# A change to a kernel

A Trainium2 kernel in raw Bass. Each change is traced through the code before it is run; then its result is given, and at the end why.

## The inputs

From the reference program:

~~~python
D_MODEL = 2048
BATCH = 1
SEQ = 512
DEPTH = 2
CHUNK = 64
EPS = 1e-6
NUM_BUCKETS = 32
MAX_DISTANCE = 1024
N_ATTN_HEADS = 16
A_HEADS = N_ATTN_HEADS
A_KV_HEADS = 4
A_HEAD_DIM = D_MODEL // 32
A_WIDTH = A_HEADS * A_HEAD_DIM
A_KV_WIDTH = A_KV_HEADS * A_HEAD_DIM
A_WINDOW = 128
B_HEADS = 4
B_QK_DIM = D_MODEL // 16
B_V_DIM = D_MODEL // 8
B_QK_WIDTH = B_HEADS * B_QK_DIM
B_V_WIDTH = B_HEADS * B_V_DIM
B_CONV = 4
C_HEADS = N_ATTN_HEADS
C_HEAD_DIM = D_MODEL // 16
C_WIDTH = C_HEADS * C_HEAD_DIM
C_LATENT = D_MODEL // 4
C_IDX_HEADS = 8
C_IDX_DIM = D_MODEL // 32
C_TOPK_MAX = 256
C_QUERY_BLOCK = 128
EVEN_WIDTHS = (A_WIDTH, A_KV_WIDTH, A_KV_WIDTH, A_WIDTH,
               B_QK_WIDTH, B_QK_WIDTH, B_V_WIDTH, B_HEADS, B_HEADS, B_V_WIDTH, B_V_WIDTH)
EVEN_IN = sum(EVEN_WIDTHS)
EVEN_OUT = A_WIDTH + B_V_WIDTH
ODD_WIDTHS = (C_WIDTH, C_LATENT, C_IDX_HEADS * C_IDX_DIM, C_IDX_DIM, C_IDX_HEADS, C_WIDTH)
ODD_IN = sum(ODD_WIDTHS)
def setup_inputs(seed: int = 0) -> dict:
    key = jax.random.key(seed)
    ks = jax.random.split(key, 24)
    ne = (DEPTH + 1) // 2
    no = DEPTH // 2
    f32 = jnp.float32
    def nrm(k, shape, scale):
        return jax.random.normal(k, shape, f32) * scale
    def gain(k, shape):
        return 1.0 + 0.02 * jax.random.normal(k, shape, f32)
    return {
        'x': nrm(ks[0], (BATCH, SEQ, D_MODEL), 1.0),
        'rel_bias': nrm(ks[1], (NUM_BUCKETS, N_ATTN_HEADS), 0.3),
        'norm_even': gain(ks[2], (ne, D_MODEL)),
        'w_in_even': nrm(ks[3], (ne, D_MODEL, EVEN_IN), D_MODEL ** -0.5),
        'a_q_norm': gain(ks[4], (ne, A_HEAD_DIM)),
        'a_k_norm': gain(ks[5], (ne, A_HEAD_DIM)),
        'a_sinks': nrm(ks[6], (ne, A_HEADS), 0.5),
        'b_conv_w': nrm(ks[7], (ne, B_CONV, 2 * B_QK_WIDTH), B_CONV ** -0.5),
        'b_conv_b': nrm(ks[8], (ne, 2 * B_QK_WIDTH), 0.02),
        'b_i_bias': nrm(ks[9], (ne, B_HEADS), 0.1),
        'b_f_bias': jnp.linspace(3.0, 6.0, B_HEADS, dtype=f32)[None, :] + nrm(ks[10], (ne, B_HEADS), 0.1),
        'b_out_norm': gain(ks[11], (ne, B_V_WIDTH)),
        'w_out_even': nrm(ks[12], (ne, EVEN_OUT, D_MODEL), EVEN_OUT ** -0.5),
        'norm_odd': gain(ks[13], (no, D_MODEL)),
        'w_in_odd': nrm(ks[14], (no, D_MODEL, ODD_IN), D_MODEL ** -0.5),
        'c_kv_norm': gain(ks[15], (no, C_LATENT)),
        'c_w_uk': nrm(ks[16], (no, C_LATENT, C_HEAD_DIM), C_LATENT ** -0.5),
        'c_w_uv': nrm(ks[17], (no, C_HEADS, C_LATENT, C_HEAD_DIM), C_LATENT ** -0.5),
        'c_q_norm': gain(ks[18], (no, C_HEAD_DIM)),
        'c_k_norm': gain(ks[19], (no, C_HEAD_DIM)),
        'w_out_odd': nrm(ks[20], (no, C_WIDTH, D_MODEL), C_WIDTH ** -0.5),
    }
def setup_inputs(seed=0):
    import zlib
    import numpy as np
    out = dict(_drawn_inputs(seed))
    spreads = {}
    factors = {'norm_even': 4.534,
     'a_q_norm': 8.0,
     'a_k_norm': 8.0,
     'a_sinks': 8.0,
     'b_conv_b': 8.0,
     'b_i_bias': 200.0,
     'b_out_norm': 7.924,
     'norm_odd': 4.739,
     'c_kv_norm': 8.0,
     'c_q_norm': 8.0,
     'c_k_norm': 8.0}
    for name, (base, spread) in spreads.items():
        noise = np.random.default_rng([zlib.crc32(name.encode()), seed]).standard_normal(out[name].shape)
        drawn = base * np.exp(spread * noise) if base else spread * noise
        out[name] = __import__('jax').numpy.asarray(drawn.astype(out[name].dtype))
    for name, factor in factors.items():
        out[name] = (out[name] * factor).astype(out[name].dtype)
    return out
~~~

## The kernel

This version passes the check below. Parts that the changes do not touch are left out, as marked.

~~~python
from contextlib import ExitStack
import numpy as np
import concourse.bass as bass
from concourse import mybir
F32 = mybir.dt.float32
F32R = mybir.dt.float32r
BF16 = mybir.dt.bfloat16
BYTES = {F32: 4, F32R: 4, BF16: 2}
ALU = mybir.AluOpType
ACT = mybir.ActivationFunctionType
AX = mybir.AxisListType.X
P = 128
D = 2048
T = 512
KT = D // P
TT = T // P
# ... lines 17 to 22 stand in the diff
FUTURE = -1e38
A_DIM, A_PAIRS, A_KV = 64, 8, 4
M_HEADS, M_QK, M_V = 4, 128, 256
C_HEADS, C_DIM, C_LAT, C_IH, C_ID, TOPK = 16, 128, 512, 8, 64, 128
# ... lines 27 to 31 left out
E0 = M0 + 8 * M_HEADS
IKW = E0 + KT
IQ0 = IKW + 1
# ... lines 35 to 38 left out
F0 = O0 + 2 * C_HEADS
# ... lines 40 to 57 left out
NREL = 640
NBUCKET = 32
class Panel:
    def __init__(self, base, j=0, per=0):
        self.n = base + per * j
        self.slot = base % 2
        self.fills = base // 2 + (per // 2) * j + 1
        self.primed = not isinstance(self.n, int) or self.n >= 2
class OwnSteps:
    def __init__(self, eng, sem):
        self.eng, self.sem, self.base, self.k = eng, sem, 0, 0
    def mark(self, ins):
        ins.then_inc(self.sem, 1)
        self.k += 1
    def settle(self):
        self.eng.wait_ge(self.sem, self.base + self.k)
    def link(self, ins):
        self.mark(ins)
        self.settle()
# ... lines 77 to 84 left out
        self.even = even
# ... lines 86 to 99 left out
EVEN, ODD = Unit(True), Unit(False)
def trunk_program(nc, panels, xT, cols_in, const_src, onehot_in, rel_in, wuk_src, outT):
# ... lines 102 to 110 left out
    def zone(start):
        at = [start]
        def place(name, shape, dt=F32):
            size = int(np.prod(shape[1:])) * BYTES[dt]
            t = nc.alloc_sbuf_tensor_at(name, shape, dt, offset=at[0])
            at[0] += -(-size // 32) * 32
            assert at[0] <= nc.sbuf_usable_end, (name, at[0])
            return t
        place.at = at
        return place
# ... lines 121 to 130 left out
    kgain = fixed("kgain", [P, 2])
    nsink = fixed("nsink", [P, 8 * A_PAIRS])
    epsc = fixed("epsc", [P, 1])
# ... lines 134 to 138 left out
    esink = fixed("esink", [P, 8])
    rinv = fixed("rinv", [P, 8])
    iwt = fixed("iwt", [P, TT, C_IH])
# ... lines 142 to 161 stand in the diff
    acol = za("acol", [P, 16])
# ... lines 163 to 171 stand in the diff
    sqx = zone(region)("sqx", [P, 4, T])
    zs = zone(s_at)
    kf = [zs(f"kf{i}", [P, T]) for i in range(2)]
    vf = [zs(f"vf{i}", [P, T]) for i in range(2)]
    ksq = [zs(f"ksq{i}", [P, T]) for i in range(2)]
    krt = zs("krt", [P, T])
    kn = zs("kn", [P, T])
    zs = zone(s_at)
    gi, gf, gu, gb, ga, g1 = (zs(f"g_{x}", [4, T]) for x in "ifuba1")
    zm = zone(region)
    cx = zm("cx", [P, 3 + T])
    cy = zm("cy", [P, T])
# ... lines 184 to 190 stand in the diff
    tho = [zm(f"tho{i}", [P, T]) for i in range(2)]
    G = [zm(f"G{i}", [P, T]) for i in range(2)]
    em = zm("em", [P, T])
    E = zm("E", [P, 1280])
# ... lines 195 to 201 left out
    V = zo("V", [P, TT, C_HEADS * C_DIM])
    kk = zo("kk", [P, T])
    q_c = zo("q_c", [P, T])
    zf_c = zo("zf_c", [P, T])
    s_o = zo.at[0]
# ... lines 207 to 209 left out
    os_c = zo("os_c", [P, T])
    bias_c = zo("bias_c", [P, 1280])
    sq_c = PT_c[:, 0:T]
    mask_c = zo("mask_c", [P, 1280], BF16)
    th_c = os_c
    zq = zone(s_o)
    kfc = zq("kfc", [P, T])
    ksqc = zq("ksqc", [P, T])
# ... lines 218 to 230 stand in the diff
    latf = zx("latf", [P, LT, T])
    sc = zx("sc", [P, 1152])
    wuk = zx("wuk", [P, LT, C_DIM])
    assert zx.at[0] <= xs_at + 4 * KT * T
# ... lines 235 to 240 left out
    SC_AT = {1: 0, 2: 256, 3: 640}
    EOFF = [0, 512, 896, 1152]
# ... lines 243 to 248 left out
    with ExitStack() as ctx:
        B = [ctx.enter_context(nc.psum_tensor(f"B{i}", [P, T], F32)) for i in range(8)]
        def sem(name):
# ... lines 252 to 260 stand in the diff
        (sq_ok, qss_mm, rtq_ok, lg_mm, bias_in, negm_ok, sk_ok, p_ok, pt_mm, pt_ok, pv_mm, os_ok, oT_mm, cat_ok,
         th_ok) = map(sem, ("sq_ok qss_mm rtq_ok lg_mm bias_in negm_ok sk_ok p_ok pt_mm pt_ok pv_mm os_ok oT_mm "
                            "cat_ok th_ok").split())
        (m_par, m_conv, m_cth, m_qk, m_bc, m_st, m_T, m_E, m_sel, m_P, m_vT, m_vA, m_gth, m_num, m_h, m_hsq, m_ss,
         m_rtk, m_cat, m_em) = map(sem, ("m_par m_conv m_cth m_qk m_bc m_st m_T m_E m_sel m_P m_vT m_vA m_gth m_num m_h "
                                   "m_hsq m_ss m_rtk m_cat m_em").split())
        res_in = [sem("res_in0"), sem("res_in1")]
        x1_out = sem("x1_out")
        y_out = [sem("y_out0"), sem("y_out1")]
        (iw_mm, iw_ok, isc_mm, rl_ok, rl_used, rl_used3, lsq_ok, lss_mm, lrt_ok, lat_ok, lath_ok, latl_ok, ck_mm,
         cksq_ok, ckss_mm, ckrt_ok, kk_ok, mask_ok, x1_ss, wuk_in) = map(sem, (
# ... lines 272 to 274 left out
        taken8 = [sem(f"taken8_{r}") for r in range(UNROLL)]
        dve_own, act_own, pool_own = sem("dve_own"), sem("act_own"), sem("pool_own")
        def u_of(u, j):
            return j if u.even else A_PAIRS + j
# ... lines 279 to 282 left out
        def _(sp):
            def load(pn):
                if pn.primed:
                    sp.wait_ge(lo_done, pn.n - 1)
                sp.dma_start(raw[pn.slot][:, :, :].rearrange("p k c -> p (k c)"),
# ... lines 288 to 297 stand in the diff
                load(Panel(1, i, 2))
        @block.gpsimd
        def _(pool):
            own = OwnSteps(pool, pool_own)
            pool.memset(epsc[:, :], EPS).then_inc(setup, 1)
# ... lines 303 to 307 left out
            pool.tensor_tensor(ss4[:, :, :], ss4[:, :, :], sq4[:, :, :], ALU.add).then_inc(x_sqp, 1)
            pool.dma_start(once[:, :], onehot_in).then_inc(tab_in, 16)
            pool.dma_start(rel_sb[:, :], rel_in).then_inc(tab_in, 16)
# ... lines 311 to 321 left out
            def mask_bias_a(unit):
                pool.wait_ge(bias_in, 16 * unit)
                pool.tensor_tensor(bias_a[:, :, :], bias_a[:, :, :], wm[:, :].unsqueeze(1).to_broadcast([P, 2, 256]),
                                   ALU.add).then_inc(bias_ok, 1)
# ... lines 326 to 331 left out
            with pool.Fori(1, M_HEADS + 1) as made:
                pool.wait_ge(cat_ok, A_PAIRS)
                pool.wait_ge(m_E, made)
                for s in range(TT):
                    blk = E[:, EOFF[s]:EOFF[s] + P]
                    last = pool.affine_select(out=blk, in_=blk, pattern=[[1, P]], compare_op=ALU.is_ge, fill=0.0,
# ... lines 338 to 345 stand in the diff
            def load_res(src, m, s):
                pool.dma_start(res[s][:, :], src[bass.ds(m, 1), :, :].rearrange("a p n -> p (a n)"))\
                    .then_inc(res_in[s], 16)
# ... lines 349 to 352 left out
            def even_out(i, last=False):
                for s in range(2):
                    m = 2 * i + s
                    pool.wait_ge(evac_done, E0 + m + 1)
# ... lines 357 to 362 left out
                    add = pool.tensor_tensor(ssum[:, :], ssum[:, :], ptmp[:, :], ALU.add)
# ... lines 364 to 382 left out
            dst = sc[:, SC_AT[t]:SC_AT[t] + T]
# ... lines 384 to 421 left out
        def _(pe):
            def mm(out, lhsT, rhs, start=True, stop=True):
                return nc.tensor.matmul(out, lhsT, rhs, start=start, stop=stop)
# ... lines 425 to 430 left out
            def main_panel(pn, conv=None, between=None, tiles=range(KT)):
                if tiles[0] == 0:
                    pe.wait_ge(lo_done, pn.n + 1)
                    if pn.primed:
                        pe.wait_ge(evac_done, pn.n - 1)
                acc, w1, w2 = B[pn.slot], wh[pn.slot], wl[pn.slot]
                for k in tiles:
                    if between and k in between:
                        between[k]()
                    if conv is not None:
                        wait_tile(conv, k)
                    mm(acc[:, :], w1[:, k, :], hh[:, k, :], k == 0, False)
                    mm(acc[:, :], w1[:, k, :], hl[:, k, :], False, False)
                    last = mm(acc[:, :], w2[:, k, :], hh[:, k, :], False, k == KT - 1)
                if tiles[-1] == KT - 1:
                    last.then_inc(mm_done, 1)
            def transpose4(bank, src, rows_=P):
                for t in range(TT):
                    last = nc.tensor.transpose(bank[:, t * P:t * P + rows_], src[:, t * P:(t + 1) * P],
# ... lines 450 to 469 stand in the diff
                pe.wait_ge(p_ok, u_of(u, j) + 1)
                n = len(u.pv)
                for i, (b, s, _) in enumerate(u.pv):
                    last = nc.tensor.transpose(B[2 + i // 4][:, (i % 4) * P:(i % 4 + 1) * P], S[:, s:s + P], ident)
                    if i % 4 == 3 or i == n - 1:
                        last.then_inc(pt_mm, 1)
            def weighted_values(u, j):
                PT, n = PT_a if u.even else PT_c, len(u.pv)
                for i, (b, _, vt) in enumerate(u.pv):
                    if i % 4 == 0:
                        pe.wait_ge(pt_ok, pt_of(u, j) + i // 4 + 1)
                    if u.even:
                        rhs = vA[:, vt, bass.ds((j // 2) * A_DIM, A_DIM)]
                    else:
                        rhs = V[:, vt, bass.ds(j * C_DIM, C_DIM)]
                    last = mm(B[6][:, b * u.ow:(b + 1) * u.ow], PT[:, i * P:(i + 1) * P], rhs,
                              i == 0 or u.pv[i - 1][0] != b, i == n - 1 or u.pv[i + 1][0] != b)
                last.then_inc(pv_mm, 1)
            def rest_of_unit(u, j):
                return {0: lambda: transpose_weights(u, j), 6: lambda: weighted_values(u, j),
                        12: lambda: outputs(u, j)}
# ... lines 491 to 507 stand in the diff
                    main_panel(Panel(3))
                if p == 0:
                    pe.wait_ge(tab_sb, 1)
                pe.wait_ge(ksq_ok, p + 1)
                mm(B[2 + p][:, :], block1, ksq[p][:, :]).then_inc(kss_mm, 1)
# ... lines 513 to 534 left out
            def head(h, first=False):
# ... lines 536 to 568 left out
                def head_squares():
                    pe.wait_ge(m_hsq, h + 1)
                    for v in range(2):
                        last = mm(B[5][:, :], ones, Tm[:, v * T:(v + 1) * T], v == 0, v == 1)
                    last.then_inc(m_ss, 1)
                main_panel(pn[7], between={2: head_squares})
# ... lines 575 to 581 stand in the diff
                main_panel(Panel(E0 + 1, i, 2))
            main_panel(Panel(IKW), conv=2)
            pe.wait_ge(x1_ss, 1)
            mm(B[7][:, :], ones, ssum[:, :]).then_inc(ss_mm, 1)
            main_panel(Panel(IKW + 1))
            main_panel(Panel(IKW + 2))
            pe.wait_ge(evac_done, IKW + 1)
            pe.wait_ge(ss_rt, 2)
            for t in range(TT):
                last = nc.tensor.transpose(B[7][:, C_IH * t:C_IH * (t + 1)], iwf[:, t * P:(t + 1) * P],
                                           ident[0:C_IH, 0:C_IH])
            last.then_inc(iw_mm, 1)
            main_panel(Panel(IKW + 3))
            main_panel(Panel(IKW + 4))
# ... lines 596 to 608 stand in the diff
                                                    11: lambda: index_scores(c + 1, 1)})
            main_panel(Panel(CKV + 3))
            pe.wait_ge(lsq_ok, LT)
# ... lines 612 to 620 left out
            for g in range(4):
# ... lines 622 to 634 left out
                for t in range(TT):
                    if (g, t) == (1, 3):
                        pe.wait_ge(ckrt_ok, 1)
                    dst = B[4 * (g % 2) + t][:, :]
                    tok = slice(t * P, (t + 1) * P)
# ... lines 640 to 644 left out
            main_panel(Panel(O0 + 1))
            pe.wait_ge(evac_done, O0 + 1)
            pe.wait_ge(kk_ok, 1)
# ... lines 648 to 656 stand in the diff
                main_panel(Panel(F0 + 1, i, 2))
        @block.scalar
        def _(act):
            own = OwnSteps(act, act_own)
            A = nc.scalar.activation
            def split_hi(pn):
                act.wait_ge(raw_in[pn.slot], 16 * pn.fills)
                if pn.primed:
                    act.wait_ge(mm_done, pn.n - 1)
                A(wh[pn.slot][:, :, :], raw[pn.slot][:, :, :], ACT.Copy).then_inc(hi_done, 1)
            def act_hi(k, gain=None):
                A(hh[:, k, :], xs[:, k, :], ACT.Copy, scale=col(gain + k) if gain is not None else 1.0)\
                    .then_inc(h_hi, 1)
            def after_q(u, j, first=False, lookahead=True):
                pn = Panel(A0 if u.even else O0, j, 2)
                act.wait_ge(mm_done, pn.n + 1)
                if not first:
                    move_blocks(u, j - 1)
# ... lines 675 to 682 stand in the diff
            def move_blocks(u, j):
                PT = PT_a if u.even else PT_c
                for i in range(u.banks):
                    act.wait_ge(pt_mm, pt_of(u, j) + i + 1)
                    w = min(T, P * len(u.pv) - i * T)
                    A(PT[:, i * T:i * T + w], B[2 + i][:, 0:w], ACT.Copy).then_inc(pt_ok, 1)
            def after_z(u, j, last=False):
                base = (A0 if u.even else O0) + 1
                S, zf, th = (S_a, zf_a, th_a) if u.even else (S_c, zf_c, th_c)
                n = 8 if u.even else 4
                act.wait_ge(qss_mm, u_of(u, j) + 1)
                A(rtq[:, 0:n], B[6][:, 0:n], ACT.Sqrt, bias=epsc[:, :], scale=u.inv_dim).then_inc(rtq_ok, 1)
# ... lines 695 to 703 stand in the diff
                for b, t, h, w, _, _, s in u.blocks:
                    ins = A(S[:, s:s + w], S[:, s:s + w], ACT.Exp, bias=negm[:, b:b + 1],
                            accum_out=sums[:, b:b + 1])
                if u.even:
                    act.wait_ge(sk_ok, j + 1)
                    ins = A(esink[:, :], sink_arg[:, :], ACT.Exp)
# ... lines 710 to 729 stand in the diff
                A(ksq[p][:, :], kf[p][:, :], ACT.Square).then_inc(ksq_ok, 1)
            for p in range(2):
                split_hi(Panel(4 + p))
                act.wait_ge(kss_mm, p + 1)
                if p:
                    act.wait_ge(kd_ok, 1)
                A(krt[:, :], B[2 + p][:, :], ACT.Sqrt, bias=epsc[:, :], scale=1.0 / A_DIM).then_inc(krt_ok, 1)
# ... lines 737 to 742 stand in the diff
            own.link(A(gu[:, :], gu[:, :], ACT.Exp, scale=-1.0))
            A(gu[:, :], gu[:, :], ACT.Ln, bias=ones[0:4, 0:1]).then_inc(gate_u, 1)
            after_q(EVEN, 0, first=True)
            act.wait_ge(acol_mm, 1)
            A(acol[:, :].rearrange("p (h t) -> p t h", t=TT), B[7][:, 0:16].rearrange("p (t h) -> p t h", t=TT),
              ACT.Copy).then_inc(acol_ok, 1)
# ... lines 749 to 752 left out
            def head(h, first=False, last=False):
# ... lines 754 to 767 left out
                for s in range(TT):
                    c = slice(EOFF[s], EOFF[s] + T - s * P)
                    ins = A(E[:, c], Tm[:, c], ACT.Exp, scale=-1.0)
# ... lines 771 to 781 left out
                A(tho[1][:, :], ogf[:, :], ACT.Tanh, scale=0.5).then_inc(m_gth, 1)
                act.wait_ge(m_h, h + 1)
                for v in range(2):
                    ins = A(Tm[:, v * T:(v + 1) * T], hn[v][:, :], ACT.Square)
                ins.then_inc(m_hsq, 1)
                ahead(6)
                act.wait_ge(evac_done, pn[6].n + 1)
                A(m_th[:, :], ogf[:, :], ACT.Tanh, scale=0.5).then_inc(m_gth, 1)
                act.wait_ge(m_ss, h + 1)
                A(em[:, :], B[5][:, :], ACT.Sqrt, bias=epsc[:, :], scale=1.0 / M_V).then_inc(m_rtk, 1)
                if not last:
# ... lines 793 to 803 stand in the diff
                act.wait_ge(evac_done, pn[7].n + 1)
                A(m_th[:, :], ogf[:, :], ACT.Tanh, scale=0.5).then_inc(m_gth, 1)
            head(0, first=True)
# ... lines 807 to 813 left out
            with act.Fori(0, KT // 2 - 1) as i:
                for s in range(2):
                    act.wait_ge(mm_done, E0 + 2 * i + s + 1)
                    split_hi(Panel(E0 + 2 + s, i, 2))
            split_hi(Panel(IKW))
            act.wait_ge(mm_done, IKW)
            for k in range(KT):
                act.wait_ge(evac_done, E0 + k + 1)
                act_hi(k, G_ODD)
            split_hi(Panel(IKW + 1))
            def ahead(n):
                act.wait_ge(mm_done, n + 1)
# ... lines 826 to 838 stand in the diff
                for h in range(C_IH):
                    act.wait_ge(isc_mm, done + 1)
                    if done >= 2 * C_IH + 4:
                        act.wait_ge(rl_used3, h - 3)
                    elif done >= 4:
                        act.wait_ge(rl_used, done - 3)
                    A(rl[done % 4][:, 0:P * (t + 1)], B[2 + done % 4][:, 0:P * (t + 1)], ACT.Relu,
                      scale=float(C_ID) ** -0.5).then_inc(rl_ok, 1)
# ... lines 847 to 865 left out
            for g in range(4):
                if g == 1:
                    act.wait_ge(ckss_mm, 1)
                    A(krc[:, :], B[7][:, :], ACT.Sqrt, bias=epsc[:, :], scale=1.0 / C_DIM).then_inc(ckrt_ok, 1)
                ahead(U0 + g)
                if g == 0:
                    act.wait_ge(rl_used3, C_IH)
                for t in range(TT):
                    ins = A(V[:, t, g * T:(g + 1) * T], B[4 * (g % 2) + t][:, :], ACT.Copy)
                ins.then_inc(evac_done, 1)
            after_z(ODD, 0)
            with act.Fori(1, C_HEADS - 1) as j:
                after_q(ODD, j)
# ... lines 879 to 888 stand in the diff
            with act.Fori(0, KT // 2 - 1) as i:
                for s in range(2):
                    act.wait_ge(mm_done, F0 + 2 * i + s + 1)
                    split_hi(Panel(F0 + 2 + s, i, 2))
        @block.vector
        def _(dve):
            own = OwnSteps(dve, dve_own)
            V_ = nc.vector
            def split_lo(pn):
                dve.wait_ge(hi_done, pn.n + 1)
                V_.tensor_tensor(wl[pn.slot][:, :, :], raw[pn.slot][:, :, :], wh[pn.slot][:, :, :].bitcast(F32),
                                 ALU.subtract).then_inc(lo_done, 1)
            def evac(pn, out, rows_=slice(0, P), out_rows=None):
                dve.wait_ge(mm_done, pn.n + 1)
                return V_.tensor_tensor(out, B[pn.slot][rows_, :], rstd[rows_, :], ALU.mult)
# ... lines 904 to 910 stand in the diff
                else:
                    ins = V_.scalar_tensor_tensor(hl[:, k, :], xs[:, k, :], col(gain + k), hi, ALU.mult, ALU.subtract)
                ins.then_inc(h_lo, 1)
            def after_q(u, j, first=False):
# ... lines 915 to 925 stand in the diff
                n, OS = u.nb, os_a if u.even else os_c
                dve.wait_ge(p_ok, u_of(u, j) + 1)
                tot = sums
# ... lines 929 to 932 left out
                dve.wait_ge(pv_mm, u_of(u, j) + 1)
                V_.tensor_tensor(OS[:, :].rearrange("p (b d) -> p b d", b=n),
                                 B[6][:, :].rearrange("p (b d) -> p b d", b=n),
                                 rinv[:, 0:n].unsqueeze(2).to_broadcast([P, n, u.ow]), ALU.mult).then_inc(os_ok, 1)
# ... lines 937 to 956 stand in the diff
                dve.wait_ge(bias_ok, u_of(u, j) + 1)
                for b, t, h, w, bank, c, s in u.blocks:
                    own.mark(V_.scalar_tensor_tensor(S[:, s:s + w], B[bank][:, c:c + w], rq[:, b:b + 1],
# ... lines 960 to 962 left out
                if u.even:
# ... lines 964 to 969 left out
                    V_.tensor_tensor(sink_arg[:, :], negm[:, :], ns, ALU.subtract).then_inc(sk_ok, 1)
                else:
                    for b, t, h, w, bank, c, s in u.blocks:
                        ins = V_.tensor_reduce(negm[:, b:b + 1], S[:, s:s + w], AX, ALU.max, negate=True)
                    ins.then_inc(negm_ok, 1)
# ... lines 975 to 993 stand in the diff
                V_.tensor_tensor(ss4[:, :, :], ss4[:, :, :], sq[:, :, :], ALU.add).then_inc(x_ss, 1)
                dve.wait_ge(x_ss, c + 1)
            dve.wait_ge(ss_rt, 1)
            own.link(V_.reciprocal(rstd[:, :], krt[:, :]))
            for p in range(2):
                evac(Panel(p), kf[p][:, :]).then_inc(evac_done, 1)
                split_lo(Panel(2 + p))
            for p in range(2):
                evac(Panel(2 + p), vf[p][:, :]).then_inc(evac_done, 1)
# ... lines 1003 to 1012 stand in the diff
            own.mark(evac(Panel(GATES), gi[:, :], slice(0, 4)))
            evac(Panel(GATES), gf[:, :], slice(32, 36)).then_inc(evac_done, 1)
            split_lo(Panel(6))
# ... lines 1016 to 1018 left out
            V_.tensor_scalar(gf[:, :], gf[:, :], cols[0:4, F_BIAS:F_BIAS + 1], None, ALU.add).then_inc(gate_f, 1)
            dve.wait_ge(gate_f, 1)
            dve.wait_ge(gate_u, 1)
            own.link(V_.scalar_tensor_tensor(gf[:, :], gf[:, :], 0.0, gu[:, :], ALU.min, ALU.subtract))
            own.link(V_.tensor_tensor_scan(gb[:, :], g1[:, :], gf[:, :], 0.0, ALU.mult, ALU.add))
            V_.tensor_tensor(ga[:, :], gi[:, :], gb[:, :], ALU.subtract).then_inc(gate_a, 1)
            dve.wait_ge(gate_a, 1)
            own.link(V_.tensor_tensor_scan(rows[:, 0, :], ga[:, :], ga[:, :], 0.0, ALU.max, ALU.max))
            V_.tensor_tensor(rows[:, 1, :], gb[:, :], rows[:, 0, :], ALU.add).then_inc(gate_a, 1)
            after_q(EVEN, 0, first=True)
            dve.wait_ge(acol_mm, 1)
            after_z(EVEN, 0, first=True)
            with dve.Fori(1, A_PAIRS) as j:
                own.enter(j, 1, EVEN_STEPS)
                after_q(EVEN, j)
                after_z(EVEN, j)
            own.leave(A_PAIRS - 1)
            def head(h, first=False, last=False):
# ... lines 1037 to 1041 left out
                V_.tensor_copy(selcur[:, :], const[0:4, bass.ds(IDENT + h, 1)].to_broadcast([4, P])).then_inc(m_par, 1)
# ... lines 1043 to 1045 left out
                for u, dst in ((0, qs), (1, ks)):
# ... lines 1047 to 1053 left out
                    for tap in range(3):
                        ins = V_.scalar_tensor_tensor(cy[:, :], cx[:, tap:tap + T], hp[:, 4 * u + tap:4 * u + tap + 1],
# ... lines 1056 to 1064 left out
                for s in range(TT):
                    ins = V_.tensor_scalar(Tm[:, EOFF[s]:EOFF[s] + T - s * P], B[5][:, s * P:T], acur[:, s:s + 1], 0.0,
# ... lines 1067 to 1072 left out
                for s, (bank, c) in enumerate([(2, 0), (3, 0), (4, 0), (3, 384)]):
                    w = T - s * P
                    e = E[:, EOFF[s]:EOFF[s] + w]
                    ins = V_.scalar_tensor_tensor(e, B[bank][:, c:c + w], 0.25 * float(M_QK) ** -0.5, e,
# ... lines 1077 to 1088 left out
                for w in range(2):
                    ins = V_.tensor_tensor(hn[w][:, :], B[2 + w][:, :], dd[:, :], ALU.mult)
# ... lines 1091 to 1136 left out
            dve.wait_ge(ss_rt, 2)
            V_.reciprocal(rstd[:, :], rt_tmp[:, :]).then_inc(rstd_ok, 1)
            dve.wait_ge(rstd_ok, 1)
            own.mark(evac(Panel(IKW), ik[0:64, :], slice(0, 64)))
# ... lines 1141 to 1149 stand in the diff
                for h in range(C_IH):
                    done = C_IH * (t - 1) + h
                    dve.wait_ge(rl_ok, done + 1)
                    src = rl[done % 4][:, 0:w]
                    if h == 0:
                        V_.tensor_scalar(dst, src, iwt[:, t, h:h + 1], None, ALU.mult).then_inc(rl_used, 1)
# ... lines 1156 to 1158 left out
                    dve.wait_ge(rl_used, done + 1)
            def take(t, rounds):
                w, at = P * (t + 1), SC_AT[t]
                dst = sc[:, at:at + w]
# ... lines 1163 to 1181 left out
            def make_mask(t):
                w, at = P * (t + 1), SC_AT[t]
# ... lines 1184 to 1220 left out
            for t in range(1, TT):
                ins = make_mask(t)
                own.mark(ins) if t < TT - 1 else ins.then_inc(mask_ok, 1)
# ... lines 1224 to 1226 left out
            with dve.Fori(1, C_HEADS - 1) as j:
                own.enter(j, 1, ODD_STEPS)
                after_q(ODD, j)
                after_z(ODD, j)
            own.leave(C_HEADS - 2)
# ... lines 1232 to 1238 stand in the diff
            def odd_out(i, last=False):
                for s in range(2):
                    pn = Panel(F0 + s, i, 2)
# ... lines 1242 to 1245 left out
                    V_.tensor_tensor(yt[s][:, :], B[pn.slot][:, :], res[s][:, :], ALU.add).then_inc(evac_done, 1)
# ... lines 1247 to 1342 left out
~~~

## The check

Each version is built for the chip and then run in the instruction-level simulator with its race detector on. The run must end, and the outputs must be finite and agree with the reference within bounds. A version can fail by a data race, a semaphore race, a deadlock, NaN or inf, wrong values, a read of memory that it has not written, or a refusal by the build. The simulator fills memory that was never written with NaN and refuses most reads of bytes that still belong to an earlier tile.

## Change 1, to the kernel above

~~~diff
--- before.py
+++ after.py
@@ -17,6 +17,7 @@
 EPS = 1e-6
 NEG = -1e30
 POOL_TILES = range(6, 14)
+MIX_ORDER = [0, 6, 1, 7, 2, 8, 3, 9, 4, 10, 5, 11, 12, 13, 14, 15]
 LO_BEFORE = [0, KT, 2 * KT - len(POOL_TILES), 3 * KT - len(POOL_TILES)]
 UNROLL = 4
 TAKEN = -3e38
@@ -142,20 +143,21 @@
     v8 = fixed("v8", [P, 8])
     region = top[0]
     za = zone(region)
-    kd = za("kd", [P, A_KV, T])
-    qm = za("qm", [P, 2, T])
+    kh = za("kh", [P, A_KV, T], F32R)
+    kl = za("kl", [P, A_KV, T], F32R)
+    qst_at = za.at[0]
+    qst = za("qst", [P, 2, T], F32R)
+    qf = za("qf", [P, T])
     sq_a = za("sq_a", [P, T])
     bias_a = za("bias_a", [P, 2, 256])
     zf_a = za("zf_a", [P, T])
     th_a = za("th_a", [P, T])
-    sz_a = za("sz_a", [P, T])
     s_at = za.at[0]
     S_a = za("S_a", [P, 8 * 256])
     pt_at = za.at[0]
     PT_a = za("PT_a", [P, 4 * T])
     os_a = za("os_a", [P, T])
     vA = za("vA", [P, TT, A_KV * A_DIM])
-    za.at[0] += 2048
     keep_at = za.at[0]
     wm = za("wm", [P, 256])
     rows = za("rows", [4, 2, T])
@@ -163,9 +165,10 @@
     hp = za("hp", [P, 12])
     acur = za("acur", [P, TT])
     selcur = za("selcur", [4, P])
-    once = za("once", [32, NREL])
-    tab = za("tab", [16, NREL])
-    rel_sb = za("rel_sb", [NBUCKET, 16])
+    zs = zone(qst_at)
+    once = zs("once", [32, NREL])
+    tab = zs("tab", [16, NREL])
+    rel_sb = zs("rel_sb", [NBUCKET, 16])
     zs = zone(s_at)
     ss4 = zs("ss4", [P, 4, T])
     sq4 = zs("sq4", [P, 4, T])
@@ -184,7 +187,7 @@
     cth = zm("cth", [P, T])
     qs = zm("qs", [P, T])
     ks = zm("ks", [P, T])
-    early_end = region + 4 * (A_KV * T + 3 * T)
+    early_end = region + 4 * (2 * A_KV * T)
     assert zm.at[0] <= early_end
     zm.at[0] = early_end
     mvf = [zm(f"mvf{i}", [P, T]) for i in range(2)]
@@ -218,13 +221,17 @@
     zq = zone(pt_o + 4 * T)
     krc = zq("krc", [P, T])
     zq = zone(region)
-    iq = zq("iq", [P, TT, T])
+    iqst = zq("iqst", [P, C_IH, T], F32R)
+    ikh = zq("ikh", [P, T], F32R)
+    ikl = zq("ikl", [P, T], F32R)
     ik = zq("ik", [P, T])
     iwf = zq("iwf", [C_IH, T])
     rl = [zq(f"rl{i}", [P, T]) for i in range(4)]
+    iqf = rl[0:2]
+    assert zq.at[0] <= region + 4 * TT * C_HEADS * C_DIM
+    zq = zone(s_o)
     latsq = zq("latsq", [P, LT, T])
-    latr = zq("latr", [P, T])
-    assert zq.at[0] <= region + 4 * TT * C_HEADS * C_DIM
+    latr = os_c
     zx = zone(xs_at)
     lath = zx("lath", [P, LT, T], F32R)
     latl = zx("latl", [P, LT, T], F32R)
@@ -252,9 +259,9 @@
             return ctx.enter_context(nc.semaphore(name))
         raw_in = [sem("raw_in0"), sem("raw_in1")]
         (hi_done, lo_done, mm_done, evac_done, h_hi, h_lo, const_in, tab_in, tab_mm, tab_sb, tab_out, toep_out,
-         x_sq, x_ss, ss_mm, ss_rt, setup, rstd_ok, cols_ok, x_sqp, h_lo2, bias_ok) = map(sem, (
+         x_sq, x_ss, ss_mm, ss_rt, setup, rstd_ok, cols_ok, x_sqp, h_lo2, bias_ok, q_hi, q_lo, kn_ok, kh_ok, iq_hi, iq_lo) = map(sem, (
              "hi_done lo_done mm_done evac_done h_hi h_lo const_in tab_in tab_mm tab_sb tab_out toep_out "
-             "x_sq x_ss ss_mm ss_rt setup rstd_ok cols_ok x_sqp h_lo2 bias_ok").split())
+             "x_sq x_ss ss_mm ss_rt setup rstd_ok cols_ok x_sqp h_lo2 bias_ok q_hi q_lo kn_ok kh_ok iq_hi iq_lo").split())
         x_in = [sem(f"x_in{i}") for i in range(4)]
         (ksq_ok, kss_mm, krt_ok, kd_ok, vT_mm, vA_ok, gate_f, gate_u, gate_a, acol_mm, acol_ok) = map(sem, (
             "ksq_ok kss_mm krt_ok kd_ok vT_mm vA_ok gate_f gate_u gate_a acol_mm acol_ok").split())
@@ -288,10 +295,10 @@
                              panels[bass.ds(pn.n, 1), :, :].rearrange("a p n -> p (a n)")).then_inc(raw_in[pn.slot], 16)
             sp.dma_start(cols[:, :], cols_in).then_inc(cols_ok, 16)
             for c in range(4):
+                if c < 2:
+                    load(Panel(c))
                 sp.dma_start(xs[:, 4 * c:4 * c + 4, :],
                              xT[4 * c:4 * c + 4, :, :].rearrange("k p n -> p k n")).then_inc(x_in[c], 16)
-                if c < 2:
-                    load(Panel(c))
             sp.dma_start(const[:, :], const_src).then_inc(const_in, 16)
             with sp.Fori(1, NPANEL // 2) as i:
                 load(Panel(0, i, 2))
@@ -338,8 +345,8 @@
                                               base=0, channel_multiplier=-1)
                 last.then_inc(m_sel, 1)
             def act_lo2(phase):
-                for i, k in enumerate(POOL_TILES):
-                    pool.wait_ge(h_hi, KT * phase + k + 1)
+                for k in POOL_TILES:
+                    pool.wait_ge(h_hi, KT * phase + MIX_ORDER.index(k) + 1)
                     pool.tensor_tensor(hl[:, k, :], xs[:, k, :], hh[:, k, :].bitcast(F32), ALU.subtract)\
                         .then_inc(h_lo2, 1)
             act_lo2(1)
@@ -450,20 +457,24 @@
                                                ident[0:rows_, 0:rows_])
                 return last
             def logits(u, j):
-                q, sq, k = (None, sq_a, kd) if u.even else (q_c, sq_c, kk)
+                sq = sq_a if u.even else sq_c
                 pe.wait_ge(sq_ok, u_of(u, j) + 1)
                 for t in range(TT):
                     w = 2 if u.even else 1
                     last = mm(B[6][:, w * t:w * t + w], sq[:, t * P:(t + 1) * P],
                               head1 if u.even else ones[:, 0:1])
                 last.then_inc(qss_mm, 1)
+                if u.even:
+                    pe.wait_ge(q_lo, j + 1)
                 for b, t, h, w, bank, c, _ in u.blocks:
                     dst = B[bank][:, c:c + w]
+                    tok = slice(t * P, (t + 1) * P)
                     if u.even:
-                        last = mm(dst, qm[:, h, t * P:(t + 1) * P],
-                                  kd[:, :, :].rearrange("p g n -> p (g n)")[:, bass.ds((j // 2) * T + (t + 1) * P - w, w)])
+                        keys = bass.ds((j // 2) * T + (t + 1) * P - w, w)
+                        mm(dst, qst[:, h, tok], kh[:, :, :].rearrange("p g n -> p (g n)")[:, keys], True, False)
+                        last = mm(dst, qst[:, h, tok], kl[:, :, :].rearrange("p g n -> p (g n)")[:, keys], False, True)
                     else:
-                        last = mm(dst, q_c[:, t * P:(t + 1) * P], kk[:, 0:w])
+                        last = mm(dst, q_c[:, tok], kk[:, 0:w])
                 last.then_inc(lg_mm, 1)
             def transpose_weights(u, j):
                 S = S_a if u.even else S_c
@@ -491,17 +502,18 @@
             def outputs(u, j):
                 pe.wait_ge(os_ok, u_of(u, j) + 1)
                 transpose4(B[7], os_a if u.even else os_c).then_inc(oT_mm, 1)
-            def sum_squares():
+            def bias_table():
                 pe.wait_ge(tab_in, 32)
                 mm(B[2][0:16, 0:512], rel_sb[:, :], once[:, 0:512])
                 mm(B[3][0:16, 0:NREL - 512], rel_sb[:, :], once[:, 512:NREL]).then_inc(tab_mm, 1)
+            def sum_squares():
                 pe.wait_ge(const_in, 16)
                 pe.wait_ge(x_ss, 2)
                 for k in range(4):
                     last = mm(B[7][:, :], ones, ss4[:, k, :], k == 0, k == 3)
                 last.then_inc(ss_mm, 1)
             main_panel(Panel(0), conv=0)
-            main_panel(Panel(1), between={8: sum_squares})
+            main_panel(Panel(1), between={6: sum_squares, 12: bias_table})
             main_panel(Panel(2))
             for p in range(2):
                 if p:
@@ -575,7 +587,7 @@
             head(0, first=True)
             with pe.Fori(1, M_HEADS) as h:
                 head(h)
-            main_panel(Panel(E0), conv=1)
+            main_panel(Panel(E0), conv=1, tiles=MIX_ORDER)
             main_panel(Panel(E0 + 1))
             with pe.Fori(1, KT // 2) as i:
                 main_panel(Panel(E0, i, 2))
@@ -596,13 +608,14 @@
             done = 0
             def index_scores(t, half):
                 nonlocal done
-                pe.wait_ge(evac_done, IQ0 + 4)
+                pe.wait_ge(iq_lo, 5)
                 w = P * (t + 1)
                 for h in range(4 * half, 4 * half + 4):
                     if done >= 4:
                         pe.wait_ge(rl_ok, done - 3)
-                    r = slice(64 * (h % 2), 64 * (h % 2) + 64)
-                    mm(B[2 + done % 4][:, 0:w], iq[r, h // 2, t * P:(t + 1) * P], ik[r, 0:w]).then_inc(isc_mm, 1)
+                    dst, tok = B[2 + done % 4][:, 0:w], slice(t * P, (t + 1) * P)
+                    mm(dst, iqst[:, h, tok], ikh[:, 0:w], True, False)
+                    mm(dst, iqst[:, h, tok], ikl[:, 0:w], False, True).then_inc(isc_mm, 1)
                     done += 1
             for c in range(3):
                 main_panel(Panel(CKV + c), between={5: lambda: index_scores(c + 1, 0),
@@ -648,9 +661,10 @@
             logits(ODD, 0)
             with pe.Fori(1, C_HEADS) as j:
                 unit(ODD, O0, j)
-            main_panel(Panel(F0), conv=3, tiles=range(KT - 1))
-            main_panel(Panel(F0 + 1), tiles=range(KT - 1), between=rest_of_unit(ODD, C_HEADS - 1))
-            main_panel(Panel(F0), conv=3, tiles=[KT - 1])
+            main_panel(Panel(F0), conv=3, tiles=MIX_ORDER[:-1])
+            main_panel(Panel(F0 + 1), tiles=range(KT - 1), between={
+                0: lambda: transpose_weights(ODD, C_HEADS - 1), 4: lambda: weighted_values(ODD, C_HEADS - 1),
+                8: lambda: outputs(ODD, C_HEADS - 1), 13: lambda: main_panel(Panel(F0), conv=3, tiles=[KT - 1])})
             main_panel(Panel(F0 + 1), tiles=[KT - 1])
             with pe.Fori(1, KT // 2) as i:
                 main_panel(Panel(F0, i, 2))
@@ -675,8 +689,11 @@
                 split_hi(Panel((A0 if u.even else O0) + 2, j, 2))
                 act.wait_ge(evac_done, pn.n + 1)
                 if u.even:
-                    A(sq_a[0:64, :], qm[0:64, 0, :], ACT.Square)
-                    A(sq_a[64:128, :], qm[64:128, 1, :], ACT.Square).then_inc(sq_ok, 1)
+                    for h in range(2):
+                        r = slice(64 * h, 64 * h + 64)
+                        ins = A(qst[r, h, :], qf[r, :], ACT.Copy)
+                    ins.then_inc(q_hi, 1)
+                    A(sq_a[:, :], qf[:, :], ACT.Square).then_inc(sq_ok, 1)
                 else:
                     act.wait_ge(pv_mm, u_of(u, j))
                     A(sq_c, q_c[:, :], ACT.Square).then_inc(sq_ok, 1)
@@ -695,9 +712,11 @@
                 if not last:
                     split_hi(Panel(base + 2, j, 2))
                 else:
-                    for k in range(8):
+                    for i, k in enumerate(MIX_ORDER[:12]):
                         act.wait_ge(cat_ok, A_PAIRS + k + 1)
                         act_hi(k)
+                        if i == 5:
+                            split_hi(Panel(F0 + 1))
                 act.wait_ge(evac_done, Panel(base, j, 2).n + 1)
                 A(th[:, :], zf[:, :], ACT.Tanh, scale=0.5).then_inc(th_ok, 1)
                 act.wait_ge(negm_ok, u_of(u, j) + 1)
@@ -710,20 +729,22 @@
                 ins.then_inc(p_ok, 1)
             act.wait_ge(cols_ok, 16)
             for c in range(4):
+                if c == 0:
+                    split_hi(Panel(0))
                 act.wait_ge(x_in[c], 16)
                 for k in range(4 * c, 4 * c + 4):
                     act_hi(k, G_EVEN)
-                if c < 2:
-                    split_hi(Panel(c))
+                if c == 2:
+                    split_hi(Panel(1))
             A(sqx[:, :, :], xs[:, 8:12, :], ACT.Square).then_inc(x_sq, 1)
             act.wait_ge(x_sqp, 1)
             A(sq4[:, :, :], xs[:, 12:16, :], ACT.Square).then_inc(x_sq, 1)
+            act.wait_ge(ss_mm, 1)
+            act.wait_ge(setup, 1)
+            A(krt[:, :], B[7][:, :], ACT.Sqrt, bias=epsc[:, :], scale=1.0 / D).then_inc(ss_rt, 1)
             act.wait_ge(tab_mm, 1)
             A(tab[:, 0:512], B[2][0:16, :], ACT.Copy)
             A(tab[:, 512:NREL], B[3][0:16, 0:NREL - 512], ACT.Copy).then_inc(tab_sb, 1)
-            act.wait_ge(ss_mm, 1)
-            act.wait_ge(setup, 1)
-            A(krt[:, :], B[7][:, :], ACT.Sqrt, bias=epsc[:, :], scale=1.0 / D).then_inc(ss_rt, 1)
             for p in range(2):
                 split_hi(Panel(2 + p))
                 act.wait_ge(evac_done, p + 1)
@@ -737,6 +758,11 @@
                 act.wait_ge(vT_mm, p + 1)
                 A(vA[:, :, p * P:(p + 1) * P], B[4 + p][:, :].rearrange("p (t d) -> p t d", t=TT),
                   ACT.Copy).then_inc(vA_ok, 1)
+                act.wait_ge(kn_ok, p + 1)
+                for a in range(2):
+                    for b in range(2):
+                        ins = A(kh[64 * b:64 * b + 64, 2 * p + a, :], kn[64 * a:64 * a + 64, :], ACT.Copy)
+                ins.then_inc(kh_ok, 1)
             split_hi(Panel(6))
             act.wait_ge(gate_f, 1)
             own.link(A(gu[:, :], gf[:, :], ACT.Abs))
@@ -793,11 +819,11 @@
                     ahead(7)
                 else:
                     act.wait_ge(mm_done, E0)
-                    for k in range(KT - 2):
+                    for k in MIX_ORDER[:KT - 2]:
                         if k >= 8:
                             act.wait_ge(m_cat, k - 7)
                         act_hi(k)
-                        if k == 2:
+                        if k == 7:
                             act.wait_ge(evac_done, pn[7].n + 1)
                             A(m_th[:, :], ogf[:, :], ACT.Tanh, scale=0.5).then_inc(m_gth, 1)
                     return
@@ -826,13 +852,24 @@
                 split_hi(Panel(n + 2))
             act.wait_ge(ss_mm, 2)
             A(rt_tmp[:, :], B[7][:, :], ACT.Sqrt, bias=epsc[:, :], scale=1.0 / D).then_inc(ss_rt, 1)
+            def index_hi(n):
+                act.wait_ge(evac_done, n + 1)
+                if n == IKW:
+                    ins = A(ikh[:, :], ik[:, :], ACT.Copy)
+                else:
+                    for h in range(2):
+                        r = slice(64 * h, 64 * h + 64)
+                        ins = A(iqst[r, 2 * (n - IQ0) + h, :], iqf[(n - IQ0) % 2][r, :], ACT.Copy)
+                ins.then_inc(iq_hi, 1)
             for n in range(IKW, IKW + 3):
                 ahead(n)
+                index_hi(n)
             act.wait_ge(iw_mm, 1)
             A(iwt[:, :, :].rearrange("p t h -> p (t h)"), B[7][:, 0:TT * C_IH], ACT.Copy,
               scale=float(C_IH) ** -0.5).then_inc(iw_ok, 1)
             for n in range(IKW + 3, CKV):
                 ahead(n)
+                index_hi(n)
             done = 0
             def relu_scores(t):
                 nonlocal done
@@ -879,10 +916,9 @@
                 after_z(ODD, j)
             after_q(ODD, C_HEADS - 1)
             after_z(ODD, C_HEADS - 1, last=True)
-            for k in range(8, KT - 1):
+            for k in MIX_ORDER[12:KT - 1]:
                 act.wait_ge(cat_ok, A_PAIRS + k + 1)
                 act_hi(k)
-            split_hi(Panel(F0 + 1))
             move_blocks(ODD, C_HEADS - 1)
             act.wait_ge(cat_ok, A_PAIRS + KT)
             act_hi(KT - 1)
@@ -904,7 +940,7 @@
             def act_lo(k, phase, gain=None):
                 if phase in (1, 3) and k in POOL_TILES:
                     return
-                dve.wait_ge(h_hi, KT * phase + k + 1)
+                dve.wait_ge(h_hi, KT * phase + (MIX_ORDER.index(k) if phase in (1, 3) else k) + 1)
                 hi = hh[:, k, :].bitcast(F32)
                 if gain is None:
                     ins = V_.tensor_tensor(hl[:, k, :], xs[:, k, :], hi, ALU.subtract)
@@ -915,11 +951,16 @@
                 base = A0 if u.even else O0
                 pn = Panel(base, j, 2)
                 if u.even:
-                    evac(pn, qm[0:64, 0, :], slice(0, 64))
-                    evac(pn, qm[64:128, 1, :], slice(64, 128)).then_inc(evac_done, 1)
+                    evac(pn, qf[:, :]).then_inc(evac_done, 1)
                 else:
                     evac(pn, q_c[:, :]).then_inc(evac_done, 1)
                 split_lo(Panel(base + 2, j, 2))
+                if u.even:
+                    dve.wait_ge(q_hi, j + 1)
+                    for h in range(2):
+                        r, o = slice(64 * h, 64 * h + 64), slice(64 - 64 * h, 128 - 64 * h)
+                        ins = V_.tensor_tensor(qst[o, h, :], qf[r, :], qst[r, h, :].bitcast(F32), ALU.subtract)
+                    ins.then_inc(q_lo, 1)
                 if not first:
                     normalise(u, j - 1)
             def normalise(u, j):
@@ -937,20 +978,21 @@
             def gate_out(u, j):
                 dve.wait_ge(oT_mm, u_of(u, j) + 1)
                 V_.scalar_tensor_tensor(xs[:, bass.ds(j, 1), :].rearrange("p a n -> p (a n)"), B[7][:, :], 0.5,
-                                        (sz_a if u.even else zf_c)[:, :], ALU.mult, ALU.mult).then_inc(cat_ok, 1)
+                                        (zf_a if u.even else zf_c)[:, :], ALU.mult, ALU.mult).then_inc(cat_ok, 1)
             def after_z(u, j, first=False, last=False):
                 base = (A0 if u.even else O0) + 1
                 S, th = (S_a, th_a) if u.even else (S_c, th_c)
-                zf, sz = (zf_a, sz_a) if u.even else (zf_c, zf_c)
+                zf = zf_a if u.even else zf_c
                 n = u.nb
                 if not first:
                     gate_out(u, j - 1)
-                    if not u.even:
-                        dve.wait_ge(cat_ok, u_of(u, j))
+                    dve.wait_ge(cat_ok, u_of(u, j))
                 evac(Panel(base, j, 2), zf[:, :]).then_inc(evac_done, 1)
                 if last:
                     for k in range(POOL_TILES[0]):
                         act_lo(k, 3)
+                        if k == 2:
+                            split_lo(Panel(F0 + 1))
                 dve.wait_ge(rtq_ok, u_of(u, j) + 1)
                 own.link(V_.reciprocal(rq[:, 0:n], rtq[:, 0:n]))
                 dve.wait_ge(lg_mm, u_of(u, j) + 1)
@@ -975,19 +1017,18 @@
                 if not last:
                     split_lo(Panel(base + 2, j, 2))
                 dve.wait_ge(th_ok, u_of(u, j) + 1)
-                own.link(V_.scalar_tensor_tensor(sz[:, :], th[:, :], 1.0, zf[:, :], ALU.add, ALU.mult))
+                own.link(V_.scalar_tensor_tensor(zf[:, :], th[:, :], 1.0, zf[:, :], ALU.add, ALU.mult))
             dve.wait_ge(cols_ok, 16)
-            own.mark(V_.memset(qm[0:64, 1, :], 0.0))
-            own.mark(V_.memset(qm[64:128, 0, :], 0.0))
             own.mark(V_.scalar_tensor_tensor(kgain[:, 0:1], col(G_AQ), float(A_DIM) ** -0.5, col(G_AK),
                                              ALU.mult, ALU.mult))
             own.mark(V_.scalar_tensor_tensor(kgain[:, 1:2], col(G_CQ), float(C_DIM) ** -0.5, col(G_CK),
                                              ALU.mult, ALU.mult))
             own.link(V_.tensor_scalar(nsink[:, :], col(SINKS, 8 * A_PAIRS), -1.0, None, ALU.mult))
+            split_lo(Panel(0))
             for k in range(KT):
                 act_lo(k, 0, G_EVEN)
-                if k in (3, 11):
-                    split_lo(Panel(k // 8))
+                if k == 11:
+                    split_lo(Panel(1))
             dve.wait_ge(x_sqp, 1)
             for c, sq in enumerate((sqx, sq4)):
                 dve.wait_ge(x_sq, c + 1)
@@ -1003,10 +1044,14 @@
                 split_lo(Panel(4 + p))
                 dve.wait_ge(krt_ok, p + 1)
                 own.link(V_.reciprocal(kn[:, :], krt[:, :]))
-                own.link(V_.scalar_tensor_tensor(kn[:, :], kf[p][:, :], kgain[:, 0:1], kn[:, :], ALU.mult, ALU.mult))
+                V_.scalar_tensor_tensor(kn[:, :], kf[p][:, :], kgain[:, 0:1], kn[:, :], ALU.mult, ALU.mult)\
+                    .then_inc(kn_ok, 1)
+                dve.wait_ge(kh_ok, p + 1)
                 for a in range(2):
+                    r, g = slice(64 * a, 64 * a + 64), 2 * p + a
                     for b in range(2):
-                        last = V_.tensor_copy(kd[64 * b:64 * b + 64, 2 * p + a, :], kn[64 * a:64 * a + 64, :])
+                        last = V_.tensor_tensor(kl[64 * b:64 * b + 64, g, :], kn[r, :], kh[r, g, :].bitcast(F32),
+                                                ALU.subtract)
                         own.mark(last) if (a, b) != (1, 1) else last.then_inc(kd_ok, 1)
                 dve.wait_ge(kd_ok, p + 1)
             dve.wait_ge(vT_mm, 2)
@@ -1141,9 +1186,18 @@
             own.mark(evac(Panel(IKW), ik[64:128, :], slice(0, 64)))
             evac(Panel(IKW), iwf[:, :], slice(64, 72)).then_inc(evac_done, 1)
             split_lo(Panel(IKW + 2))
+            dve.wait_ge(iq_hi, 1)
+            V_.tensor_tensor(ikl[:, :], ik[:, :], ikh[:, :].bitcast(F32), ALU.subtract).then_inc(iq_lo, 1)
             for p in range(4):
-                evac(Panel(IQ0 + p), iq[:, p, :]).then_inc(evac_done, 1)
+                if p >= 2:
+                    dve.wait_ge(iq_lo, p)
+                evac(Panel(IQ0 + p), iqf[p % 2][:, :]).then_inc(evac_done, 1)
                 split_lo(Panel(IQ0 + p + 2))
+                dve.wait_ge(iq_hi, p + 2)
+                for i in range(2):
+                    r, o, h = slice(64 * i, 64 * i + 64), slice(64 - 64 * i, 128 - 64 * i), 2 * p + i
+                    ins = V_.tensor_tensor(iqst[o, h, :], iqf[p % 2][r, :], iqst[r, h, :].bitcast(F32), ALU.subtract)
+                ins.then_inc(iq_lo, 1)
             def add_scores(t):
                 w, at = P * (t + 1), SC_AT[t]
                 dst = sc[:, at:at + w]
@@ -1232,7 +1286,6 @@
             after_q(ODD, C_HEADS - 1)
             after_z(ODD, C_HEADS - 1, last=True)
             act_lo(KT - 2, 3)
-            split_lo(Panel(F0 + 1))
             normalise(ODD, C_HEADS - 1)
             gate_out(ODD, C_HEADS - 1)
             act_lo(KT - 1, 3)
~~~

### Trace

1. Hunks in order.
- `MIX_ORDER` is a permutation of 0..15.
- Layout: `kd`, `qm`, `sz_a` and the 2048-byte pad go. `kh`, `kl`, `qst`, `qf` come. `once`, `tab`, `rel_sb` move to `zone(qst_at)`.
- `early_end` becomes 16384 bytes past `region`. Odd side: `iqst`, `ikh`, `ikl`, `iqf = rl[0:2]`, `latsq` at `s_o`, `latr = os_c`.
- New semaphores: `q_hi q_lo kn_ok kh_ok iq_hi iq_lo`.
- SP loads panels 0 and 1 before the x chunks. Pool's `act_lo2` waits by `MIX_ORDER.index`.
- PE: even logits and index scores become two matmuls each; `bias_table` splits from `sum_squares`; E0, F0 and F0+1 are reordered.
- ACT and DVE: hi/lo splits, reordered conversions, an earlier F0+1 split, `zf_a` gated in place.

2. Layout in units of 2048 bytes. `kh` 0-4, `kl` 4-8, `qst` 8-10, `qf` 10-11, `sq_a` 11-12, `bias_a` 12-13, `zf_a` 13, `th_a` 14, `S_a` 15-19, `PT_a` 19-23, `os_a` 23, `vA` 24-26, so `keep_at` is 26. The old one was 23. Growth is 6144 bytes, less 2560+2560+64 moved out: net +960. The total cannot be formed from the printed lines. `cx`, `cy`, `cth`, `qs`, `ks` need 10272 bytes, under 16384. Odd region: 8+1+1+1+1+4 = 16 units against `4*TT*2048` = 32768 bytes, which is 16 units: the `<=` holds exactly.

3. Even query arithmetic. For h=0, rows 0:64 of `qst` hold hi and rows 64:128 hold `qf[0:64]` minus hi. For h=1 the halves swap. `kh[64b.., 2p+a]` holds the same key in both halves, and so does `kl`. The two matmuls give (hi+lo)(kh+kl), with start True then False in each block. DVE inputs `qf[r]` and `qst[r,h]` start on one quadrant, as do `kn[r]` and `kh[r,g]`. Zero padding is no longer needed. The values are right.

4. Query reuse. Can DVE overwrite `qf` for j=1 while ACT squares it for j=0? DVE waits `rtq_ok` 1, which follows `qss_mm`, then `sq_ok`. Can ACT overwrite `qst` under PE? ACT waits `evac_done` of q1, and DVE issued that after `lg_mm` 1. `q_lo` j+1 gates each PE unit, including j=7 with value 8. The in-place `zf_a`: `gate_out(j-1)` reads it, `cat_ok` j is waited, then the evacuation writes. Ordered.

5. Keys. p=0: DVE increments `kn_ok`, ACT waits 1 and writes `kh`, DVE waits `kh_ok` 1 and writes `kl`. ACT reaches that after `vT_mm` 1. Could PE need Panel 5 before `vT_mm` 1? Panel 5 needs `split_hi(Panel(5))`, which ACT already placed after its `vT_mm` 1 wait, so PE must have it earlier. p=1 overwrites `kn` only after `kh_ok` 1. Whether PE waits on `kd_ok` 2 before `vT_mm` 2 is in left-out lines.

6. Start. DVE now does `split_lo(Panel(0))` first, needing `hi_done` 1; ACT does it before x chunk 0, and SP loads that panel first. Panel 1 is split by ACT after chunk 2 and by DVE at k=11. PE meets `sum_squares` at k=6 of Panel 1; `x_ss` 2 needs no later PE result. `bias_table` at 12 then uses B[2] and B[3]. ACT does `ss_rt`, then `tab_mm`. No cycle.

7. The moved table. `once` occupies bytes 0-2560 from `qst_at`, `tab` 2560-5120, `rel_sb` 5120-5184. `qst` is 0-4096 and `qf` 4096-6144. PE's reads of `once` and `rel_sb` precede `tab_mm`, and PE's later `mm_done` covers them. ACT writes `tab` and increments `tab_sb`. The semaphore named `tab_out` points to a DMA that carries `tab` to DRAM; its issue is in left-out lines. The Trainium skill's page on DMA bandwidth and descriptors says that only the full completion count shows a transfer finished.

8. Who orders that DMA read before the new overwrite? DVE's `evac(pn, qf[:, :])` for unit 0 waits only `mm_done`. The panel behind it waits `lo_done`, `evac_done` and raw loads: SP, ACT, DVE, PE. Among printed waits, Pool's later result reaches DVE through `dve.wait_ge(bias_ok, ...)` in `after_z`, after `qf` and `qst` are already written. `setup` and `x_sqp` come before the table exists. The diff adds no wait on `tab_out`. The old place was private as regards the query buffers, so no hidden line needed such an order. Bytes 4096-5120 of partitions 0-15 are read by DMA and written by DVE without a visible edge; ACT's `qst` copy overlaps bytes 2560-4096 in the same way. Time separates them widely, but time is not an order.

9. Index branch. `iq_hi` runs 1..5 for IKW..IKW+4, and `iq_lo` the same. DVE p=0 waits `iq_hi` 2, p=3 waits 5. `iqf[0]` is rewritten at p=2 after `iq_lo` 2 and after ACT's hi copy. PE waits `iq_lo` 5 before scores, so ReLU writes to `rl[0:2]` come after all `iqf` reads. Head h=2p+i matches the old `h // 2`, `h % 2`. ACT's `iw_mm` wait needs only IKW+2 and `evac_done` IKW+1. Sound.

10. `latsq` at `s_o` lies under `kfc` and `ksqc`; those are computed from the normalised latent, after the squares are summed. `latr` shares `os_c`, unused until unit 0. The deciding writes are left out.

11. Mixed order. DVE tiles 0..5,14,15 and Pool tiles 6..13 each appear ascending, so counts still map. E0 starts at k=0 and stops at 15. In the last mLSTM head ACT raises `h_hi` by 4 (0,6,1,7) before waiting on panel 7's evacuation. If DVE converted tile 2 first it would need the fifth: those DVE lines are left out.

12. Tail. ACT does 0,6,1,7,2,8, splits F0+1, then six more. DVE tile 2 needs five, then `split_lo(Panel(F0+1))`: satisfied. PE runs F0 tiles through 14, then F0+1 with weights at 0, values at 4, outputs at 8, and F0 tile 15 at 13. `oT_mm` at 8 lets `cat_ok`, hi and lo of tile 15 complete before 13. Accumulators B[0] and B[1] are separate banks, so their groups do not disturb each other. No hang.

13. Weighing. Arithmetic, counts and the tail hold. The weak spot is step 8: `tab` now shares bytes with `qf` and `qst`, and nothing printed orders the outgoing table DMA before them. A left-out wait could supply it. Smaller doubts are step 11's hidden DVE order and the 960 bytes. The forecast is a data race at the first query evacuation, held with moderate confidence.

Verdict before the run: it fails with a data race (chance of passing: 46 in 100).

### Result

The version failed with a data race.

~~~text
RaceCondition: Single-core race (core 0)
WRITE(qf_76) without proper synchronization with prior op READ(tab_92) that updates tab_out to 16, but this WRITE only waited on tab_out >= 0. The prior op is SDMA packets on SWDGE queue 0 (qPoolDynamic) engines 0,1,2,3,4,5,6,7,8,9,10,11,12,13,14,15 (#2 on engine 0).
Prior Instruction I-215 :  PL DMACopy wait:S[tab_sb]>=1 out=[dt.float32@tab_d_set:[[640, 16], [1, 640]]] in=[dt.float32@tab_92_set:[[640, 16], [1, 640]]] queue=qPoolDynamic mode=Copy oob_is_err=True cce_op=AluOpType.bypass single_packet=False ant_dge_precooked=False  update:S[tab_out]+=16
Current Instruction I-4663 : DVE TensorTensor wait:S[mm_done]>=6 out=[dt.float32@qf_76_set:[[512, 128], [1, 512]]] in=[dt.float32@B1_set:[[512, 128], [1, 512]], dt.float32@rstd_60_set:[[512, 128], [1, 512]]] op=AluOpType.mult  update:S[evac_done]++1
~~~

## Trying a fix

Steps 7 and 8 already found this fault. READ(tab_92) is I-215, Pool's DMA raising `tab_out` to 16; WRITE(qf_76) is DVE's I-4663, waiting only `mm_done` 6. The repair makes DVE wait for `tab_out` 16 before unit 0's `qf` evacuation; ACT's `qst` copy inherits that order through `evac_done`.

~~~diff
--- before.py
+++ after.py
@@ -1071,4 +1071,5 @@
             own.link(V_.tensor_tensor_scan(rows[:, 0, :], ga[:, :], ga[:, :], 0.0, ALU.max, ALU.max))
             V_.tensor_tensor(rows[:, 1, :], gb[:, :], rows[:, 0, :], ALU.add).then_inc(gate_a, 1)
+            dve.wait_ge(tab_out, 16)
             after_q(EVEN, 0, first=True)
             dve.wait_ge(acol_mm, 1)
~~~

The full count of 16 orders the whole table read before DVE writes `qf`, and ACT writes `qst` only after the `evac_done` that follows. The outgoing DMA needs only `tab_sb`, which ACT raised before this point, so no cycle is visible. No step count of `own` changes. The risk is a fault the race hid: DVE's left-out conversion order in the last mLSTM head, or an overlap of the moved `latsq` and `latr`. A pass is somewhat more likely. Chance of passing: 73 in 100.

The patched version passed the check.

The run confirms that the missing order was the only fault the check meets; the patched version was not run on a chip. The added wait cures it and gives up no part of the change, only the freedom of the first query evacuation to start before the table DMA ends. "ACT's `qst` copy inherits that order" is true but not needed: that copy touches no byte of `tab`. No run tested a hunk alone.

## Why change 1 failed

A compute engine may overwrite a buffer that a DMA reads only once it is ordered after the end of that read, which that DMA's full completion count shows. The Trainium skill's page on DMA bandwidth and descriptors says that a lower count does not show which bytes are done. The fault comes from `zone(qst_at)`; before the change `tab` stood after `selcur`, apart from `qm`. On a chip the same order is missing: a late DMA would carry query bytes into the bias table, though how often was not run.

The trace in hindsight. The forecast was right, and step 8 decided it. Step 7's byte ranges recount correctly. One claim of step 8 is false: ACT's `qst` copies do not overlap `tab`. They write partitions 0 to 63 at bytes 0 to 2048 and partitions 64 to 127 at bytes 2048 to 4096, while `tab` lies on partitions 0 to 15 from byte 2560; there it is DVE's low half for h=1 that overlaps, later in the same queue as the `qf` write. Step 1 is also loose: SP loads Panel 1 after x chunk 0, not before all the x chunks. Neither changes the forecast. Step 7 inferred the DMA from the name `tab_out`, and step 8's "The old place was private" rested on unprinted allocations; the message confirms the DMA and the missing wait. Steps 5, 10 and 11 left points to unprinted lines. The patched version passes with only the added wait, so for the simulator it settles the hidden `kd_ok` order, the `latsq` and `latr` reuse, the DVE tile order in the last head and the 960 bytes of growth.

To carry over. When a change moves a buffer that a DMA reads onto bytes that compute engines write later, check that each of those writes is ordered, directly or through other waits, after that DMA's full completion count.
